# A change to a kernel

A Trainium2 kernel in raw Bass. Each change is traced through the code before it is run; then its result is given, and at the end why.

## The inputs

From the reference program:

~~~python
D_MODEL = 1024
BATCH = 1
SEQ = 256
DEPTH = 1
DEC_BATCH = 8
DEC_SEQ = 1
PAST_LEN = 2048
PAGE_SIZE = 128
D_MIX = D_MODEL
CONV_CH = D_MIX // 2
CONV_WIDTH = 31
GDN_HEADS = 4
GDN_DK = 128
GDN_DV = 128
GDN_QK = GDN_HEADS * GDN_DK
GDN_V = GDN_HEADS * GDN_DV
QKV_CH = 2 * GDN_QK + GDN_V
SHORT_CONV = 4
GDN_CHUNK = 64
N_MEM = 256
X_HEADS = 4
X_HEAD_DIM = D_MODEL // X_HEADS
N_EXPERTS = 32
TOP_K = 4
D_EXPERT = D_MODEL
SWIGLU_LIMIT = 7.0
SWIGLU_ALPHA = 1.702
NORM_EPS = 1e-6
OFF_QKV = 2 * CONV_CH
OFF_Z = OFF_QKV + QKV_CH
OFF_A = OFF_Z + GDN_V
OFF_B = OFF_A + GDN_HEADS
P_IN = OFF_B + GDN_HEADS
kernel_name = 'hymba_conformer_gdn_moe_step'
~~~

The reference program's inputs, by name, type and shape:

~~~text
x_prompt: float32 [1, 256, 1024]
mem_prompt: float32 [1, 256, 1024]
x_sample: float32 [8, 1, 1024]
state_conformer_conv: float32 [1, 8, 30, 512]
state_gdn_conv: float32 [1, 8, 3, 1536]
state_gdn: float32 [1, 8, 4, 128, 128]
cache_mem_k: float32 [1, 8, 256, 4, 256]
cache_mem_v: float32 [1, 8, 256, 4, 256]
w_in: float32 [1, 1024, 3080]
b_glu: float32 [1, 1024]
w_dw: float32 [1, 31, 512]
b_dw: float32 [1, 512]
ln_g: float32 [1, 512]
ln_b: float32 [1, 512]
w_sc: float32 [1, 4, 1536]
a_log: float32 [1, 4]
dt_bias: float32 [1, 4]
g_onorm: float32 [1, 128]
w_out: float32 [1, 1024, 1024]
g_mix: float32 [1, 1024]
g_xattn: float32 [1, 1024]
g_mem: float32 [1, 1024]
w_xq: float32 [1, 1024, 1024]
w_mk: float32 [1, 1024, 1024]
w_mv: float32 [1, 1024, 1024]
w_xo: float32 [1, 1024, 1024]
g_moe: float32 [1, 1024]
w_router: float32 [1, 1024, 32]
b_router: float32 [1, 32]
w_gu: float32 [1, 32, 1024, 2048]
b_gu: float32 [1, 32, 2048]
w_dn: float32 [1, 32, 1024, 1024]
b_dn: float32 [1, 32, 1024]
g_final: float32 [1024]
~~~

## The kernel

This version passes the check below. Parts that the changes do not touch are left out, as marked.

~~~python
import math
from contextlib import ExitStack
import concourse.bass as bass
from concourse import mybir
ALU = mybir.AluOpType
ACT = mybir.ActivationFunctionType
AX = mybir.AxisListType
F32 = mybir.dt.float32
I32 = mybir.dt.int32
# ... lines 10 to 22 stand in the diff
    jobs += [("z", 0), ("tail_g", 2), ("decay_small",)]
    jobs += [("decay_row", 0), ("decay_row", 1), ("beta_row", 0), ("beta_row", 1)]
    jobs += [("l2", f) for f in (4, 5, 6, 7, 0, 1, 2, 3)] + [("z", 1), ("kk", 0), ("kk", 1), ("z", 2)]
    jobs += [("inv_t", 0, 0), ("inv_t", 0, 1)]
# ... lines 27 to 29 left out
    for lv in range(1, levels):
        jobs += turned[lv] + [("inv_x", lv, 0), ("inv_x", lv, 1)]
        jobs += solved[lv] + [("inv_d", lv, 0), ("inv_d", lv, 1)]
        if lv < levels - 1:
            jobs += merged[lv] + [("inv_t", lv, 0), ("inv_t", lv, 1)]
    jobs += [("s_rd",), ("w_neg",), ("v_new", 0), ("mem_t", 0), ("mem_t", 1), ("state", 0), ("o_t", 0), ("s_vrow",)]
    jobs += [("mem_t", 2), ("mem_t", 3), ("v_new", 1), ("mem_t", 4), ("mem_t", 5), ("state", 1), ("o_t", 1)]
    jobs += [("mem_t", 6), ("mem_t", 7), ("mk", 0)]
    jobs += [("s_outer", g) for g in range(sample_groups)]
    jobs += [("mk", 1), ("mk", 2), ("mk", 3)]
    jobs += [("o_norm", h) for h in range(4)] + [("mk_t", j) for j in range(4)]
    jobs += [("ln_mean",), ("mv", 0), ("ln_var",), ("mv", 1)]
    jobs += [("w_out", d) for d in range(8)]
    jobs += [("q_s",), ("x_norm",)] + [("xq", d) for d in range(8)]
    for t in range(2):
        jobs += [("score", t, 0), ("score", t, 1)]
    jobs += [("mv", 2), ("s_score_t",), ("mv", 3)]
    for t in range(2):
        jobs += [("prob_t", t, 0), ("prob_t", t, 1)]
    jobs += [("s_prob_t",)] + [("attn", d) for d in range(4)] + [("s_attn", 0), ("attn", 4), ("attn", 5)]
    jobs += [("s_attn", 1), ("attn", 6), ("attn", 7), ("s_attn_t",)]
    jobs += [("xo", d) for d in range(8)]
# ... lines 52 to 54 left out
def bass_hymba_step(nc, a, outs):
# ... lines 56 to 59 left out
    TP = x_prompt.shape[1]
    TS = x_sample.shape[0]
    T = TP + TS
    D = x_prompt.shape[2]
    KT = D // P
    NT = TP // P
    H = st_gdn.shape[2]
    BH = TS * H
    E = w_gu.shape[1]
    TAPS = w_dw.shape[1]
    HC = TAPS - 1
    SC = w_sc.shape[1]
    HS = SC - 1
    QF = w_sc.shape[2] // P
    CF = w_dw.shape[2] // P
    NMEM = mem_prompt.shape[1]
    XH = cache_k.shape[3]
    XD = cache_k.shape[4]
# ... lines 78 to 85 left out
    ROWS = [(0, 0, P), (1, P, P), (2, TP, TS)]
    with ExitStack() as ctx:
# ... lines 88 to 91 left out
        def sem(name):
            if name not in sems:
                sems[name] = ctx.enter_context(nc.semaphore(name))
            return sems[name]
# ... lines 96 to 101 left out
        def ps(key):
            return bank[job(key) % 8]
        def open_bank(pe, key):
            n = job(key)
            if key not in TAIL and n >= 8:
                pe.wait_ge(sem(f"drained{n % 8}"), n // 8)
# ... lines 108 to 112 left out
        def filled(ins, key):
            ins.then_inc(sem(f"filled{job(key) % 8}"), 1)
        def drained(ins, key):
            ins.then_inc(sem(f"drained{job(key) % 8}"), 1)
        def wait_filled(eng, *key):
            eng.wait_ge(sem(f"filled{job(key) % 8}"), uses(key))
        def wait_drained(eng, *key):
            eng.wait_ge(sem(f"drained{job(key) % 8}"), uses(key))
        ring = sb("ring", [P, 12, 2048])
        region_m = sb("region_m", [P, 8192])
        region_p = sb("region_p", [P, 10560])
        scratch = ring[:, 8:12, :].rearrange("p s n -> p (s n)")
        def carve(base, at, n, dims=None, **sizes):
            v = base[:, at:at + n]
            return v.rearrange(dims, **sizes) if dims else v
        ident = sb("ident", [P, P])
# ... lines 129 to 133 left out
        xT = sb("xT", [P, KT, T])
        hT = sb("hT", [P, KT, T])
        mix = sb("mix", [P, KT, T])
# ... lines 137 to 140 left out
        wab = sb("wab", [P, KT, E])
        iota_s = wab.rearrange("p k n -> p (k n)")[:, 0:2 * SLOTS]
        own_slot = wab.rearrange("p k n -> p (k n)")[:, 2 * SLOTS:2 * SLOTS + E]
        wr = sb("wr", [P, KT, E])
        br_bc = sb("br_bc", [P, E])
        small = sb("small", [P, 512])
# ... lines 147 to 153 stand in the diff
        glu = carve(region_p, 6372, CF * (HC + T), "p (f t) -> p f t", f=CF)
        conv = carve(region_p, 7548, CF * T, "p (f t) -> p f t", f=CF)
        zg = carve(region_p, 8604, H * T, "p (f t) -> p f t", f=H)
        masks = carve(region_p, 9660, LEVELS * P, "p (l n) -> p l n", l=LEVELS)
        short_rows = scratch[0:TS * HS, 0:QF * P]
        short_hist = carve(scratch, 1536, QF * TS * HS, "p (f b j) -> p f b j", f=QF, b=TS)
        mix_sq = mix
# ... lines 161 to 163 left out
        k_bg, v_beta, k_dec, inv_u, intra, q_g = (tiles(region_m, 1024 * i) for i in range(6))
        v_new = tiles(region_m, 6144)
        w_neg = carve(region_m, 7168, 512, "p (h n) -> p h n", h=H)
        state = carve(region_m, 7680, 512, "p (h n) -> p h n", h=H)
# ... lines 168 to 170 left out
        conv_hist = carve(scratch, 6656, CF * TS * HC, "p (f b j) -> p f b j", f=CF, b=TS)
        tail_rows = carve(scratch, 7616, 512)
        tail_g_rows = [conv_rows[0:HS + TS, 0, :], conv_rows[0:HS + TS, 1, :], tail_rows[64:64 + HS + TS, :]]
        memT = carve(region_m, 0, KT * NMEM, "p (c t) -> p c t", c=KT)
        mkT = carve(region_m, 2048, KT * NMEM, "p (c t) -> p c t", c=KT)
        mem_tok = carve(region_p, 3204, 2 * D, "p (t d) -> p t d", t=2)
        mk_tok = carve(region_m, 4096, 2 * D, "p (t d) -> p t d", t=2)
        mv_tok = carve(region_m, 6144, 2 * D, "p (t d) -> p t d", t=2)
# ... lines 179 to 238 left out
        def pcol(name, i):
            return par[:, 0, PR[name] + i:PR[name] + i + 1]
        def dw(tap, f):
            return par[:, 1, tap * CF + f:tap * CF + f + 1]
        ab = small[:, 0:24].rearrange("p (t n) -> p t n", t=3)
        dtb = small[:, 24:28]
        alog = small[:, 28:32]
# ... lines 246 to 265 left out
        x_ss = small[:, 444:447]
        x_rs = small[:, 448:451]
# ... lines 268 to 275 left out
        def cols(w, c0):
            return w[0, :, c0:c0 + 512].rearrange("(k p) n -> p k n", p=P)
        GROUPS = [("qkv", w_in, 1024), ("qkv", w_in, 1536), ("qkv", w_in, 2048), ("z", w_in, 2560),
                  ("glu_b", w_in, 512), ("glu_a", w_in, 0), ("mk", w_mk, 0), ("mk", w_mk, 512),
                  ("mv", w_mv, 0), ("w_out", w_out, 0), ("w_out", w_out, 512), ("xq", w_xq, 0), ("xq", w_xq, 512),
                  ("mv", w_mv, 512), ("xo", w_xo, 0), ("xo", w_xo, 512)]
        LAST = [("qkv", 3), ("qkv", 7), ("qkv", 11), ("z", 3), ("glu_b", 3), ("glu_a", 3), ("mk", 1), ("mk", 3),
                ("mv", 1), ("w_out", 3), ("w_out", 7), ("xq", 3), ("xq", 7), ("mv", 3), ("xo", 3), ("xo", 7)]
        def wslot(g):
            return ring[:, 2 * (g % 4):2 * (g % 4) + 2, :].rearrange("p s n -> p (s n)").rearrange(
                "p (k n) -> p k n", k=KT)
# ... lines 287 to 295 left out
        extra = [v.rearrange("p a b -> p (a b)")[:, 0:2 * D] for v in (hT, mix)]
        def slot_of(n, first):
            return n if first and n <= EXTRA else (n - 1) % NSLOT
        def piece_slot(j):
            if j < 6:
                return ring[:, 2 * j:2 * j + 2, :].rearrange("p s n -> p (s n)")
            return region_m[:, 4096 * (j - 6):4096 * (j - 5)]
        def gu_rows(j, v):
            return extra[v] if j == EXTRA else piece_slot(j)[:, 2 * v * D:2 * (v + 1) * D]
        def landed(q, n):
            return 48 * q + 16 * ((n - 1) // NSLOT + 1)
        def landed_first(n):
            return 32 if n == EXTRA else 16 if n < EXTRA else 16 * ((n - 1) // NSLOT + 1)
        @block.sync
# ... lines 310 to 316 stand in the diff
                    sp.wait_ge(sem("tails_out"), 16 * 8)
                    sp.wait_ge(sem("conv_done"), CF)
                    sp.wait_ge(sem("state_p_out"), 16)
# ... lines 320 to 330 left out
            def param(row0, n, src):
                sp.dma_start(rows[row0:row0 + n, 0, :], src).then_inc(sem("param_in"), 16)
            for g, (_, w, c0) in enumerate(GROUPS):
# ... lines 334 to 336 left out
                if g == 1:
                    for name, w1, n in (("xattn", g_xattn, 8), ("mem", g_mem, 8), ("moe", g_moe, 8),
                                        ("b_glu", b_glu, 8), ("b_dw", b_dw, CF), ("ln_g", ln_g, CF), ("ln_b", ln_b, CF),
                                        ("onorm", g_onorm, 1)):
                        param(PR[name], n, w1[0].rearrange("(c p) -> c p", p=P))
                    param(PR["w_sc"], SC * QF, w_sc[0].rearrange("j (f p) -> (j f) p", p=P))
                    sp.dma_start(rows[0:DW_ROWS, 1, :], w_dw[0].rearrange("j (f p) -> (j f) p", p=P)).then_inc(
                        sem("param_in"), 16)
                if g == 7:
# ... lines 346 to 351 left out
                        wait_drained(sp, "qk", c)
                    sp.dma_start(s_state[1], half[1]).then_inc(sem("s_state_in"), 16)
                    wait_drained(sp, "k_tok", 1)
# ... lines 355 to 361 stand in the diff
                if n < 4:
                    wait_filled(sp, *LAST[12 + n])
                elif n == 4:
# ... lines 365 to 373 left out
            wait_filled(sp, "s_attn_t")
            src = piece_src(EXTRA // PIECES, EXTRA % PIECES)
            for v in range(2):
                sp.dma_start(extra[v], src[:, 2 * v * D:2 * (v + 1) * D]).then_inc(sem(f"piece{EXTRA}"), 16)
# ... lines 378 to 390 left out
            sp.dma_start(g_bc, g_final.rearrange("(o n) -> o n", o=1).to_broadcast([P, D])).then_inc(sem("g_bc_in"), 16)
# ... lines 392 to 398 left out
        def _(pool):
# ... lines 400 to 417 left out
            pool.affine_select(out=tri_strict[:, :], in_=tri_strict[:, :], compare_op=ALU.is_gt, fill=0.0, base=0,
                               pattern=[[1, P]], channel_multiplier=-1).then_inc(sem("const"), 1)
            pool.wait_ge(sem("const"), 1)
# ... lines 421 to 436 left out
            pool.dma_start(o_short_s[0, :, 0:HS - 1, :], st_short[0, :, 1:HS, :]).then_inc(sem("stores"), 16)
            wait_filled(pool, "ab")
# ... lines 439 to 446 left out
            for j in range(3):
                wait_drained(pool, "tail_g", j)
                c0 = j * 512
                pool.dma_start(o_short_p[0, 0, :, c0:c0 + 512], tail_g_rows[j][0:HS, :]).then_inc(sem("tails_out"), 16)
                pool.dma_start(o_short_s[0, :, HS - 1, c0:c0 + 512], tail_g_rows[j][HS:HS + TS, :]).then_inc(
# ... lines 452 to 467 left out
            for b in range(TS):
                if b >= 4:
                    pool.wait_ge(sem("k_used"), b - 3)
                pool.dma_start(q_bc[:, b % 4, :], q_scratch[b:b + 1, :].to_broadcast([P, D])).then_inc(
# ... lines 472 to 478 left out
            pool.dma_start(bias_sb[0:E, :], b_gu[0, :, 0:D]).then_inc(sem("biases_in"), 16)
            pool.dma_start(bias_sb[E:2 * E, :], b_gu[0, :, D:2 * D]).then_inc(sem("biases_in"), 16)
            pool.dma_start(bias_sb[2 * E:3 * E, :], b_dn[0]).then_inc(sem("biases_in"), 16)
            pool.wait_ge(sem("stores"), 32)
        @block.tensor
# ... lines 484 to 494 stand in the diff
            def token_sums(key, sq, s, copies):
                open_bank(pe, key)
                pe.wait_ge(sem(s), 1)
# ... lines 498 to 508 left out
            def narrow(key, w, ready):
                open_bank(pe, key)
                for k in range(KT):
                    ready(k)
                    j = k % 4
                    m = pe.matmul(ps(key)[j * E:(j + 1) * E, 0:T], w[:, k, :], hT[:, k, :], start=(k < 4),
                                  stop=(k >= 4))
                filled(m, key)
            def fold_rows(key, src, n):
                open_bank(pe, key)
                wait_drained(pe, src)
                pe.wait_ge(sem("fold"), 1)
                for t, r0, m in ROWS:
# ... lines 522 to 528 stand in the diff
                              ones[:, :].unsqueeze(1).to_broadcast([P, r, P]), start=True, stop=True)
            pe.wait_ge(sem("ones_set"), 1)
            for key in sorted(JOB, key=JOB.get):
# ... lines 532 to 538 stand in the diff
                    pe.wait_ge(sem("gmix_in"), 16)
                    filled(pe.transpose(ps(key)[:, 0:8], rows[0:8, 0, :], ident[0:8, 0:8]), key)
                elif kind == "param":
                    if key[1] == 0:
                        pe.wait_ge(sem("param_in"), 16 * 10)
# ... lines 544 to 557 stand in the diff
                    pe.wait_ge(sem("short_in"), 16)
                    n = TS * HS
                    for f in range(QF):
                        ins = pe.transpose(ps(key)[:, f * n:(f + 1) * n], short_rows[:, f * P:(f + 1) * P],
                                           ident[0:n, 0:n])
# ... lines 563 to 573 stand in the diff
                    project(key, 4, key[1], hT, T)
                elif kind == "glu_a":
                    project(key, 5, key[1], hT, T)
                elif kind == "decay_small":
# ... lines 578 to 737 left out
                elif kind in ("mk", "mv"):
# ... lines 739 to 741 left out
                    pe.wait_ge(sem(f"group{g % 4}"), 16 * (g // 4 + 1))
# ... lines 743 to 762 left out
                elif kind == "conv_hist":
                    open_bank(pe, key)
                    pe.wait_ge(sem("conv_rows_in"), 16)
                    for u in range(2):
                        f = 2 * key[1] + u
                        for a2 in range(2):
                            c0 = (2 * u + a2) * 120
# ... lines 770 to 772 left out
                elif kind == "tail_g":
                    open_bank(pe, key)
                    for u in range(4):
                        wait_drained(pe, "qkv", 4 * key[1] + u)
# ... lines 777 to 802 left out
                elif kind == "q_s":
                    open_bank(pe, key)
                    for g in (11, 12):
                        pe.wait_ge(sem(f"group{g % 4}"), 16 * (g // 4 + 1))
                    for k in range(KT):
                        pe.wait_ge(sem("h_xattn"), k + 1)
                        for h in range(XH):
                            c0 = (h % 2) * XD
# ... lines 811 to 881 left out
                elif kind == "xo":
                    if key[1] == 0:
                        for d in range(8):
                            wait_drained(pe, "attn", d)
                        wait_drained(pe, "s_attn_t")
# ... lines 887 to 889 left out
                elif kind == "logits":
                    pe.wait_ge(sem("wr_in"), 32)
                    narrow(key, wr, lambda k: pe.wait_ge(sem("h_moe"), k + 1))
                elif kind == "logits_t":
                    fold_rows(key, "logits", E)
                elif kind == "h_tok":
                    t, hf = divmod(key[1], 2)
                    _, r0, m = ROWS[t]
# ... lines 898 to 1019 left out
            def residual_rows(t, hf):
                _, r0, m = ROWS[t]
# ... lines 1022 to 1024 left out
            def scatter_rows(t, stop):
                _, r0, m = ROWS[t]
# ... lines 1027 to 1058 left out
            pe.wait_ge(sem("y_ready"), last + 2)
            for t in range(3):
                scatter_rows(t, True)
        @block.scalar
# ... lines 1063 to 1073 stand in the diff
                ins.then_inc(sem("act_step"), 1)
                act.wait_ge(sem("act_step"), chain[0])
            def ln_exp_table():
                act.preload_act_table_set("natural_log_exp_and_others")
# ... lines 1078 to 1082 left out
            def gain_and_square(kind, d, gain, sq, h_sem, sq_sem):
                wait_drained(act, kind, d)
                act.mul(hT[:, d, :], xT[:, d, :], pcol(gain, d)).then_inc(sem(h_sem), 1)
                act.activation(sq[:, d * T:(d + 1) * T], xT[:, d, :], ACT.Square).then_inc(sem(sq_sem), 1)
            def token_roots(key, n, dst, s, bias):
                wait_filled(act, *key)
                link(act.activation(dst[0:n, :], ps(key)[0:n, 0:6:2], ACT.Ln, bias=eps_t[0:n, 0:1], scale=1.0 / D))
                drained(act.activation(dst[0:n, :], dst[0:n, :], ACT.Exp, scale=-0.5, bias=bias), key)
# ... lines 1091 to 1108 stand in the diff
            load(br_bc, b_router[0:1, :].to_broadcast([P, E]), "wr_in")
            def softplus_parts():
                act.wait_ge(sem("dt_sum"), 1)
                ln_exp_table()
# ... lines 1113 to 1115 left out
                link(act.activation(ealog, alog, ACT.Exp))
                act.activation(eb, ab[:, :, 4:8], ACT.Exp, scale=-1.0).then_inc(sem("softplus"), 1)
            def silu_qkv(f):
                act.wait_ge(sem("qkv_conv"), f + 1)
                act.activation(qkv[:, f, :], qkv[:, f, :], ACT.Silu).then_inc(sem("qkv_silu"), 1)
            def tail_g(j):
                wait_filled(act, "tail_g", j)
                drained(act.copy(tail_g_rows[j], ps(("tail_g", j))[0:HS + TS, :]), ("tail_g", j))
            for f in range(QF):
                wait_filled(act, "qkv", f)
# ... lines 1126 to 1134 stand in the diff
                    for j in range(2):
                        wait_filled(act, "conv_hist", j)
                        drained(act.copy(conv_hist[:, 2 * j:2 * j + 2].rearrange("p f b j -> p (f b j)"),
                                         ps(("conv_hist", j))[:, 0:480]), ("conv_hist", j))
                if f >= 1:
                    silu_qkv(f - 1)
            def z_copy(i):
                wait_filled(act, "z", i)
                drained(act.copy(zg[:, i, :], ps(("z", i))[:, 0:T]), ("z", i))
# ... lines 1144 to 1146 left out
            for f in range(2 * H):
                act.wait_ge(sem("qkv_silu"), f + 1)
                act.activation(mix_sq[:, f, :], qkv[:, f, :], ACT.Square).then_inc(sem("qk_sq"), 1)
# ... lines 1150 to 1157 left out
            for c in range(NT):
                wait_filled(act, "beta_row", c)
                drained(act.copy(beta_row[c].rearrange("p h n -> p (h n)"), ps(("beta_row", c))[:, :]),
# ... lines 1161 to 1172 left out
            wait_drained(act, "param", 0)
# ... lines 1174 to 1180 left out
            for key in order[JOB[("inv_t", 0, 0)]:JOB[("mk", 0)]]:
                if key[0] == "inv_x":
                    lv, c = key[1:]
                    wait_filled(act, *key)
                    drained(act.copy(inv_x[c].rearrange("p h n -> p (h n)"), ps(key)[:, :]), key)
# ... lines 1186 to 1189 left out
                elif key[0] == "tail_c":
                    wait_filled(act, "tail_c")
                    drained(act.copy(tail_rows[0:HC + TS, :], ps(("tail_c",))[0:HC + TS, :]), ("tail_c",))
                elif key[0] == "s_krow":
                    wait_filled(act, "s_krow")
                    drained(act.copy(k_row, ps(("s_krow",))[:, 0:P]), ("s_krow",))
                elif key[0] == "s_decay":
# ... lines 1197 to 1199 left out
                    drained(act.copy(s_beta, ps(("s_decay",))[:, BH:2 * BH]), ("s_decay",))
                elif key[0] == "s_read":
                    m = key[1]
                    wait_filled(act, "s_read", m)
                    drained(act.copy(s_prod[m], ps(("s_read", m))[:, :]), ("s_read", m))
                elif key[0] == "w_neg":
                    wait_filled(act, "w_neg")
                    drained(act.mul(w_neg.rearrange("p h n -> p (h n)"), ps(("w_neg",))[:, :], -1.0), ("w_neg",))
                elif key[0] == "v_new":
                    c = key[1]
                    wait_filled(act, "v_new", c)
                    drained(act.copy(v_new[c].rearrange("p h n -> p (h n)"), ps(("v_new", c))[:, :]), ("v_new", c))
                elif key[0] == "mem_t":
                    c = key[1]
                    wait_filled(act, "mem_t", c)
                    drained(act.mul(memT[:, c, :], ps(("mem_t", c))[:, 0:NMEM], pcol("mem", c)), ("mem_t", c))
# ... lines 1216 to 1221 left out
            for j in range(4):
                hf, t = divmod(j, 2)
                wait_filled(act, "mk", j)
                drained(act.mul(mk_tok[:, t, hf * 512:(hf + 1) * 512], ps(("mk", j))[:, :], m_rs[:, t:t + 1]),
                        ("mk", j))
            wait_drained(act, "s_rd")
            for h in range(H):
                wait_drained(act, "o_t", 1)
                act.activation(mix[:, h, :], mix[:, H + h, :], ACT.Square).then_inc(sem("o_sq"), 1)
            for h in range(H):
                wait_filled(act, "o_norm", h)
                drained(act.activation(mix[:, h, :], ps(("o_norm", h))[:, 0:T], ACT.Ln, bias=eps_t[:, 0:1],
# ... lines 1234 to 1236 left out
            act.activation(mix[:, 0:H, :], mix[:, 0:H, :], ACT.Exp, scale=-0.5).then_inc(sem("o_inv_root"), 1)
            def mv_copy(j):
                hf, t = divmod(j, 2)
                wait_filled(act, "mv", j)
                drained(act.mul(mv_tok[:, t, hf * 512:(hf + 1) * 512], ps(("mv", j))[:, :], m_rs[:, t:t + 1]),
                        ("mv", j))
            for j in range(4):
                wait_filled(act, "mk_t", j)
                drained(act.copy(mkT[:, 2 * j:2 * j + 2, :].rearrange("p a b -> p (a b)"), ps(("mk_t", j))[:, :]),
                        ("mk_t", j))
            wait_drained(act, "ln_mean")
            act.activation(glu[:, :, 0:T], conv, ACT.Square).then_inc(sem("ln_sq"), 1)
# ... lines 1249 to 1253 left out
            for f in range(CF):
                act.activation(mix[:, f, :], conv[:, f, :], ACT.Silu, scale=pcol("ln_g", f),
                               bias=pcol("ln_b", f)).then_inc(sem("mix_conv"), 1)
# ... lines 1257 to 1267 left out
            for d in range(8):
                wait_filled(act, "xq", d)
                drained(act.copy(qT[:, d, :], ps(("xq", d))[:, 0:T]), ("xq", d))
            for t in range(2):
                for hp in range(2):
                    act.wait_ge(sem("neg_max"), 2 * t + hp + 1)
                    for u in range(2):
                        h = 2 * hp + u
                        ins = act.activation(probs[:, t, h, :], ps(("score", t, hp))[:, u * NMEM:(u + 1) * NMEM],
                                             ACT.Exp, scale=x2_rs[:, t:t + 1], bias=nmx[:, 4 * t + h:4 * t + h + 1],
                                             accum_out=ssum[:, 4 * t + h:4 * t + h + 1])
# ... lines 1279 to 1282 left out
            act.activation(s_pr, ps(("s_score_t",))[0:BH, 0:NMEM], ACT.Exp, bias=smx[0:BH, 0:1],
                           accum_out=smx[0:BH, 1:2]).then_inc(sem("s_exp"), 1)
            mv_copy(3)
            for t in range(2):
                for hp in range(2):
                    wait_filled(act, "prob_t", t, hp)
                    drained(act.copy(pT[:, 2 * hp:2 * hp + 2, :, t * P:(t + 1) * P],
# ... lines 1290 to 1292 left out
            drained(act.copy(s_attn_rows, ps(("s_attn", 0))[:, :]), ("s_attn", 0))
# ... lines 1294 to 1296 left out
            drained(act.copy(folded, ps(("logits",))[:, 0:T]), ("logits",))
# ... lines 1298 to 1304 left out
            for i in range(6):
# ... lines 1306 to 1308 left out
                drained(act.mul(h_tok[0:m, t, hf * 512:(hf + 1) * 512].rearrange("p (s v q) -> p s v q", s=2, v=2),
# ... lines 1310 to 1316 left out
            def scatter_matrix(i, n):
                act.wait_ge(sem("scat_t"), i + 1)
                act.copy(scat, bank[n][:, 0:T]).then_inc(sem("scat_sb"), 1)
            def gathered_rows(i):
                act.wait_ge(sem("gathered"), i + 1)
                act.copy(hg_rows, bank[2][:, :]).then_inc(sem("hg_rows_ready"), 1)
# ... lines 1323 to 1334 left out
            def act_columns(i, n):
                act.wait_ge(sem("act_turned"), i + 1)
                act.copy(act_t.rearrange("p c m -> p (c m)"), bank[n][:, :]).then_inc(sem("act_t_ready"), 1)
            with act.Fori(0, last) as i:
# ... lines 1339 to 1344 left out
                act.copy(y_rows, bank[5][:, :]).then_inc(sem("y_ready"), 1)
# ... lines 1346 to 1351 left out
            act.copy(y_rows, bank[5][:, :]).then_inc(sem("y_ready"), 1)
# ... lines 1353 to 1358 left out
            def final_squares(t, hf):
# ... lines 1360 to 1366 left out
                act.activation(squared, ps(("y_t", i))[0:m, :],
                               ACT.Square, accum_out=f_ss[0:m, i:i + 1]).then_inc(sem("f_ss"), 1)
# ... lines 1369 to 1378 left out
        def _(dve):
# ... lines 1380 to 1384 left out
            def add_squares(sq, k, s):
                dve.wait_ge(sem(f"{s}_sq"), k + 1)
                ins = dve.tensor_tensor(sq[:, 0:T], sq[:, 0:T], sq[:, k * T:(k + 1) * T], ALU.add)
# ... lines 1388 to 1390 left out
                    ins.then_inc(sem(f"{s}_sum"), 1)
            dve.memset(u_raw[:, :, 0:HS], 0.0)
            dve.memset(glu[:, :, 0:HC], 0.0)
# ... lines 1394 to 1420 stand in the diff
                sem("fold"), 1)
            wait_drained(dve, "param", 1)
            wait_filled(dve, "short_hist")
            drained(dve.tensor_copy(short_hist.rearrange("p f b j -> p (f b j)"),
                                    ps(("short_hist",))[:, 0:QF * TS * HS]), ("short_hist",))
            wait_drained(dve, "short_hist")
            def decay_inputs():
                wait_filled(dve, "ab")
                drained(dve.tensor_copy(folded, ps(("ab",))[:, 0:T]), ("ab",))
                wait_filled(dve, "ab_t")
                dve.wait_ge(sem("ab_par"), 32)
                dve.tensor_copy(ab[:, 0:2, :], ps(("ab_t",))[:, 0:16].rearrange("p (t n) -> p t n", t=2))
                drained(dve.tensor_copy(ab[0:TS, 2, :], ps(("ab_t",))[0:TS, 16:24]), ("ab_t",))
                wait_drained(dve, "ab_t")
                dve.tensor_tensor(tt_, ab[:, :, 0:4], dtb.unsqueeze(1).to_broadcast([P, 3, H]), ALU.add).then_inc(
                    sem("dt_sum"), 1)
            def conv_short(f):
                wait_drained(dve, "qkv", f)
                for j in range(SC):
                    w = pcol("w_sc", j * QF + f)
                    src = u_raw[:, f, j:j + TP]
                    if j == 0:
                        link(dve.tensor_scalar(qkv[:, f, 0:TP], src, w, None, ALU.mult))
                        link(dve.tensor_scalar(qkv[:, f, TP:T], short_hist[:, f, :, 0], w, None, ALU.mult))
                    elif j < HS:
                        link(dve.scalar_tensor_tensor(out=qkv[:, f, TP:T], in0=short_hist[:, f, :, j], scalar=w,
                                                      in1=qkv[:, f, TP:T], op0=ALU.mult, op1=ALU.add))
                    else:
                        link(dve.scalar_tensor_tensor(out=qkv[:, f, TP:T], in0=u_raw[:, f, HS + TP:HS + T], scalar=w,
# ... lines 1450 to 1472 left out
            for c in range(NT):
                dve.tensor_tensor(inv_x[c], tri[:, :].unsqueeze(1).to_broadcast([P, H, P]),
                                  g_log[:, c, :].unsqueeze(2).to_broadcast([P, H, P]), ALU.mult).then_inc(
                    sem("decay_row"), 1)
            for c in range(NT):
                dve.tensor_tensor(inv_t[c], ident[:, :].unsqueeze(1).to_broadcast([P, H, P]),
                                  beta[:, c, :].unsqueeze(2).to_broadcast([P, H, P]), ALU.mult).then_inc(
# ... lines 1480 to 1501 left out
            def unit_vectors(n, fs):
                dve.wait_ge(sem("inv_len"), n)
                for f in fs:
                    dve.tensor_tensor(qkv[:, f, :], qkv[:, f, :], inv_len[:, f, :], ALU.mult).then_inc(
# ... lines 1506 to 1525 left out
            def conv_some(n):
                for f, j in conv_steps[:n]:
# ... lines 1528 to 1536 left out
                    elif j == TAPS:
                        wait_drained(dve, "conv_hist", f // 2)
# ... lines 1539 to 1546 left out
                    else:
                        dve.tensor_scalar(sample, sample, pcol("b_dw", f), None, ALU.add).then_inc(
# ... lines 1549 to 1555 left out
            for key in order[JOB[("inv_t", 0, 0)]:JOB[("w_neg",)]]:
# ... lines 1557 to 1559 left out
                if key == ("inv_x", 2, 0):
                    dve.tensor_tensor(s_kq.rearrange("p (b h) -> p h b", b=TS), qkv[:, 0:H, TP:T],
                                      qkv[:, H:2 * H, TP:T], ALU.mult).then_inc(sem("s_kq"), 1)
                    dve.tensor_tensor(q_g[1], q_g[1], qkv[:, 0:H, P:2 * P], ALU.mult).then_inc(sem("q_g"), 1)
# ... lines 1564 to 1589 left out
                elif key[0] == "inv_d":
                    lv, c = key[1:]
                    wait_filled(dve, *key)
                    drained(dve.copy_predicated(inv_u[c], masks[:, lv, :].bitcast(U32).unsqueeze(1).to_broadcast(
# ... lines 1594 to 1620 left out
            drained(dve.tensor_tensor(mix[:, H:2 * H, TP:T], s_o.rearrange("p (b h) -> p h b", b=TS),
                                      s_kq.rearrange("p (b h) -> p h b", b=TS), ALU.add), ("s_rd",))
            def o_rows(c):
                wait_filled(dve, "o_t", c)
                drained(dve.tensor_copy(mix[:, H:2 * H, c * P:(c + 1) * P], by_head(("o_t", c))), ("o_t", c))
# ... lines 1626 to 1629 left out
            drained(dve.tensor_tensor(v_blocks, ps(("s_vrow",))[:, 0:P].unsqueeze(1).to_broadcast([P, 8, P]),
# ... lines 1631 to 1653 left out
            dve.scalar_tensor_tensor(out=mix[:, H:2 * H, :], in0=mix[:, H:2 * H, :], scalar=pcol("onorm", 0),
                                     in1=mix[:, 0:H, :], op0=ALU.mult, op1=ALU.mult).then_inc(sem("o_scaled"), 1)
# ... lines 1656 to 1662 left out
            dve.tensor_tensor(conv, conv, rn[:, 0, :].unsqueeze(1).to_broadcast([P, CF, T]), ALU.mult).then_inc(
                sem("ln_scaled"), 1)
            dve.wait_ge(sem("z_silu"), 1)
            dve.tensor_tensor(mix[:, H:2 * H, :], mix[:, H:2 * H, :], zg, ALU.mult).then_inc(sem("mix_gdn"), 1)
            def add_to_x(kind, d):
                wait_filled(dve, kind, d)
                drained(dve.tensor_tensor(xT[:, d, :], xT[:, d, :], ps((kind, d))[:, 0:T], ALU.add), (kind, d))
# ... lines 1670 to 1723 left out
            drained(dve.tensor_tensor(s_attn_rows, s_attn_rows, ps(("s_attn", 1))[:, :], ALU.add), ("s_attn", 1))
            for d in range(6, 8):
                attn_rows(d)
            wait_filled(dve, "s_attn_t")
            v = ps(("s_attn_t",))[:, :].rearrange("p (e u m q b h) -> p e u m q b h", e=2, u=2, m=2, q=2, b=TS)
# ... lines 1729 to 1733 left out
            drained(ins, ("s_attn_t",))
# ... lines 1735 to 1792 left out
            def add_rows(i):
                for n in range(8):
                    d = ADD_ORDER[n]
                    dve.wait_ge(sem("scattered"), 8 * i + (n + 1))
                    dve.tensor_tensor(xT[:, d, :], xT[:, d, :], bank[SCATTER_BANKS[n % 4]][:, 0:T], ALU.add).then_inc(
                        sem("scat_added"), 1)
            def expert_column(e):
                dve.tensor_copy(one_hot, fold[:, bass.ds(e, 1)].to_broadcast([P, SLOTS])).then_inc(sem("one_hot"), 1)
# ... lines 1801 to 1811 left out
            for dst, n in ((last_quad_i, E // UNROLL), (last_item_i, E)):
                dve.tensor_scalar(dst[:, :], cmax[:, 4:5], float(n), -1.0, ALU.mult, ALU.add).then_inc(
# ... lines 1814 to 1828 left out
            with dve.Fori(0, last) as i:
# ... lines 1830 to 1833 left out
                dve.tensor_scalar(posm[:, :, bass.ds(prev, 1)], posm[:, :, bass.ds(prev, 1)], -float(RANKED), None,
                                  ALU.add).then_inc(sem("pos_moved"), 1)
# ... lines 1836 to 1845 left out
            def final_sum(t):
                m = ROWS[t][2]
                dve.wait_ge(sem("f_ss"), 2 * t + 2)
                dve.tensor_tensor(f_sum[0:m, t:t + 1], f_ss[0:m, 2 * t:2 * t + 1], f_ss[0:m, 2 * t + 1:2 * t + 2],
                                  ALU.add).then_inc(sem("f_sum"), 1)
# ... lines 1851 to 1886 left out
~~~

## The check

Each version is built for the chip and then run in the instruction-level simulator with its race detector on. The run must end, and the outputs must be finite and agree with the reference within bounds. A version can fail by a data race, a semaphore race, a deadlock, NaN or inf, wrong values, a read of memory that it has not written, or a refusal by the build. The simulator fills memory that was never written with NaN and refuses most reads of bytes that still belong to an earlier tile. The race detector takes semaphore waits and drains, with what follows from them, as order. Queue order serves between TensorE's matmuls and transposes, except in the row-tile case below; on another engine it does not order a compute instruction's write after an earlier compute instruction's read, whatever the distance. It also counts as data races, when nothing orders them, two engines on one PSUM bank and 32-partition quadrant, reads included; two matmuls from different row tiles of one tiling mode into one bank and quadrant; and two Pool instructions in which different Q7 cores both read or both write the same 16 partitions, the cores being counted from each operand's start partition. A wait on an engine's compute instruction covers its earlier compute instructions. Most reads of SBUF or PSUM bytes last written under another tensor's name are refused, padding included.

## Change 1, to the kernel above

~~~diff
--- before.py
+++ after.py
@@ -10,13 +10,11 @@
 U32 = mybir.dt.uint32
 P = 128
 def pre_moe_jobs(levels, sample_groups):
-    jobs = [("gmix",)] + [("xn_t", c) for c in range(8)]
-    jobs += [("qkv", 0), ("param", 0), ("param", 1), ("short_hist",), ("ab",), ("qkv", 1), ("ab_t",), ("x_t", 0)]
-    for f in range(2, 4):
-        jobs += [("qkv", f), ("x_t", f - 1)]
-    jobs += [("conv_hist", j) for j in range(2)]
+    jobs = [("x_t", c) for c in range(6)] + [("gmix",), ("x_t", 6), ("x_t", 7), ("x_root",)]
+    jobs += [("qkv", 0), ("param", 0), ("param", 1), ("short_hist",), ("ab",), ("qkv", 1), ("ab_t",)]
+    jobs += [("qkv", 2), ("qkv", 3)] + [("conv_hist", j) for j in range(2)]
     for f in range(4, 9):
-        jobs += [("qkv", f), ("x_t", f - 1)]
+        jobs += [("qkv", f)]
         if f == 6:
             jobs += [("tail_g", 0)]
     jobs += [("qkv", 9), ("qkv", 10), ("tail_g", 1), ("qkv", 11)]
@@ -147,7 +145,7 @@
         eps_t = sb("eps_t", [P, 4])
         inv_len = carve(region_m, 0, 2 * H * T, "p (f t) -> p f t", f=2 * H)
         x_tok = carve(region_m, 0, 3 * D, "p (t d) -> p t d", t=3)
-        xn_tok = carve(region_m, 3 * D, 3 * D, "p (t d) -> p t d", t=3)
+        x_sq = carve(region_m, 3 * D, 3 * D, "p (t d) -> p t d", t=3)
         u_raw = carve(region_p, 0, QF * (HS + T), "p (f t) -> p f t", f=QF)
         qkv = carve(region_p, 3204, QF * T, "p (f t) -> p f t", f=QF)
         rows = carve(region_p, 3204, 2 * P, "p (a n) -> p a n", a=2)
@@ -310,7 +308,14 @@
         def _(sp):
             sp.dma_start(x_tok[:, 0, :], x_prompt[0, 0:P, :]).then_inc(sem("x0_in"), 16)
             sp.dma_start(x_tok[0:TS, 2, :], x_sample[:, 0, :]).then_inc(sem("xs_in"), 16)
-            sp.dma_start(x_tok[:, 1, :], x_prompt[0, P:2 * P, :]).then_inc(sem("x1_in"), 16)
+            for k, s in ((0, "group0a"), (4, "group0")):
+                sp.dma_start(wslot(0)[:, k:k + 4, :], w_in[0, k * P:(k + 4) * P, GROUPS[0][2]:GROUPS[0][2] + 512].rearrange(
+                    "(k p) n -> p k n", p=P)).then_inc(sem(s), 16)
+            sp.dma_start(wab[:, :, 0:2 * H], w_in[0, :, 3072:3080].rearrange("(k p) n -> p k n", p=P)).then_inc(
+                sem("wab_in"), 16)
+            sp.dma_start(short_rows, st_short[0].rearrange("b j c -> (b j) c")).then_inc(sem("short_in"), 16)
+            sp.dma_start(dtb, dt_bias[0:1, :].to_broadcast([P, H])).then_inc(sem("ab_par"), 16)
+            sp.dma_start(alog, a_log[0:1, :].to_broadcast([P, H])).then_inc(sem("ab_par"), 16)
             def load_kv(i):
                 if i == 0:
                     sp.wait_ge(sem("s_state_out"), 32)
@@ -355,7 +360,8 @@
                     sp.dma_start(mem_tok, mem_prompt[0].rearrange("(t p) d -> p t d", p=P)).then_inc(sem("mem_in"), 16)
                 if g >= 4:
                     wait_filled(sp, *LAST[g - 4])
-                sp.dma_start(wslot(g), cols(w, c0)).then_inc(sem(f"group{g % 4}"), 16)
+                if g:
+                    sp.dma_start(wslot(g), cols(w, c0)).then_inc(sem(f"group{g % 4}"), 16)
             for i in range(NKV, 2 * TS):
                 load_kv(i)
             for n in (0, 1, 4, 5, 6, 7, 2, 3):
@@ -484,11 +490,16 @@
         def _(pe):
             def project(key, g, f, src, width, ready=None):
                 open_bank(pe, key)
-                pe.wait_ge(sem(f"group{g % 4}"), 16 * (g // 4 + 1))
+                if key == ("qkv", 0):
+                    pe.wait_ge(sem("group0a"), 16)
+                else:
+                    pe.wait_ge(sem(f"group{g % 4}"), 16 * (g // 4 + 1))
                 w = wslot(g)
                 for k in range(KT):
                     if ready is not None:
                         ready(k)
+                    if key == ("qkv", 0) and k == 4:
+                        pe.wait_ge(sem("group0"), 16)
                     m = pe.matmul(ps(key)[:, 0:width], w[:, k, f * P:(f + 1) * P], src[:, k, 0:width],
                                   start=(k == 0), stop=(k == KT - 1))
                 filled(m, key)
@@ -522,7 +533,8 @@
                     ins = pe.matmul(ps(key)[0:m, n * t:n * t + n], folded[:, r0:r0 + m], fold[:, 0:n], start=True,
                                     stop=True)
                 filled(ins, key)
-            BUSY = {("gmix",): 3, ("xn_t", 0): 4, ("s_attn_t",): 1, ("xo", 0): 3}
+            BUSY = {("x_t", 0): (4, 4), ("x_t", 2): (1, 1), ("x_t", 4): (1, 1), ("x_t", 6): (1, 1), ("x_root",): (3, 1),
+                    ("qkv", 0): (4, 1), ("s_attn_t",): (1, 4), ("xo", 0): (3, 4)}
             def stay_busy(dst, n, r=4):
                 for _ in range(n):
                     pe.matmul(dst[:, 0:r * P].rearrange("p (r n) -> p r n", r=r), ones[:, :],
@@ -532,7 +544,7 @@
                 kind = key[0]
                 if key in BUSY:
                     open_bank(pe, key)
-                    stay_busy(ps(key), BUSY[key])
+                    stay_busy(ps(key), *BUSY[key])
                 if kind == "gmix":
                     open_bank(pe, key)
                     pe.wait_ge(sem("const"), 1)
@@ -544,14 +556,22 @@
                     n = PAR_ROWS if key[1] == 0 else DW_ROWS
                     open_bank(pe, key)
                     filled(pe.transpose(ps(key)[:, 0:n], rows[0:n, key[1], :], ident[0:n, 0:n]), key)
-                elif kind in ("xn_t", "x_t"):
+                elif kind == "x_t":
                     c = key[1]
-                    rows_in = xn_tok if kind == "xn_t" else x_tok
-                    open_bank(pe, key)
+                    open_bank(pe, key)
+                    if c == 0:
+                        pe.wait_ge(sem("const"), 1)
                     for t, r0, m in ROWS:
-                        if key == ("xn_t", 0):
-                            pe.wait_ge(sem(f"xn{t}"), 1)
-                        ins = pe.transpose(ps(key)[:, r0:r0 + m], rows_in[0:m, t, c * P:(c + 1) * P], ident[0:m, 0:m])
+                        if c == 0:
+                            pe.wait_ge(sem(("x0_in", "x1_in", "xs_in")[t]), 16)
+                        ins = pe.transpose(ps(key)[:, r0:r0 + m], x_tok[0:m, t, c * P:(c + 1) * P], ident[0:m, 0:m])
+                    filled(ins, key)
+                elif kind == "x_root":
+                    open_bank(pe, key)
+                    pe.wait_ge(sem("x_rs"), 1)
+                    for t, r0, m in ROWS:
+                        ins = pe.matmul(ps(key)[:, r0:r0 + m], x_rs[0:m, t:t + 1].to_broadcast([m, P]),
+                                        ident[0:m, 0:m], start=True, stop=True)
                     filled(ins, key)
                 elif kind == "short_hist":
                     open_bank(pe, key)
@@ -563,11 +583,11 @@
                     filled(ins, key)
                 elif kind == "ab":
                     pe.wait_ge(sem("wab_in"), 16)
-                    narrow(key, wab, lambda k: wait_drained(pe, "xn_t", k))
+                    narrow(key, wab, lambda k: pe.wait_ge(sem("h_mix"), k + 1))
                 elif kind == "ab_t":
                     fold_rows(key, "ab", 2 * H)
                 elif kind == "qkv":
-                    project(key, key[1] // 4, key[1] % 4, hT, T, lambda k: wait_drained(pe, "xn_t", k))
+                    project(key, key[1] // 4, key[1] % 4, hT, T, lambda k: pe.wait_ge(sem("h_mix"), k + 1))
                 elif kind == "z":
                     project(key, 3, key[1], hT, T)
                 elif kind == "glu_b":
@@ -1063,11 +1083,8 @@
         def _(act):
             def load(dst, src, s):
                 act.dma_start(dst, src).then_inc(sem(s), 16)
+            load(x_tok[:, 1, :], x_prompt[0, P:2 * P, :], "x1_in")
             load(rows[PR["mix"]:PR["mix"] + 8, 0, :], g_mix[0].rearrange("(c p) -> c p", p=P), "gmix_in")
-            load(short_rows, st_short[0].rearrange("b j c -> (b j) c"), "short_in")
-            load(dtb, dt_bias[0:1, :].to_broadcast([P, H]), "ab_par")
-            load(alog, a_log[0:1, :].to_broadcast([P, H]), "ab_par")
-            load(wab[:, :, 0:2 * H], w_in[0, :, 3072:3080].rearrange("(k p) n -> p k n", p=P), "wab_in")
             chain = [0]
             def link(ins):
                 chain[0] += 1
@@ -1091,18 +1108,15 @@
                 wait_drained(act, *key)
             ln_exp_table()
             act.wait_ge(sem("x0_in"), 16)
-            act.activation(xn_tok[:, 0, :], x_tok[:, 0, :], ACT.Square, accum_out=x_ss[:, 0:1]).then_inc(
+            act.activation(x_sq[:, 0, :], x_tok[:, 0, :], ACT.Square, accum_out=x_ss[:, 0:1]).then_inc(
                 sem("x_ss"), 1)
             act.wait_ge(sem("const"), 1)
             act.wait_ge(sem("x_ss"), 3)
             link(act.activation(x_rs, x_ss, ACT.Ln, bias=eps_t[:, 0:1], scale=1.0 / D))
             act.activation(x_rs, x_rs, ACT.Exp, scale=-0.5).then_inc(sem("x_rs"), 1)
-            act.wait_ge(sem("x_rs"), 1)
-            act.mul(xn_tok[:, 1, :], x_tok[:, 1, :], x_rs[:, 1:2]).then_inc(sem("xn1"), 1)
-            wait_drained(act, "gmix")
-            for c in range(1, 8, 2):
-                wait_filled(act, "xn_t", c)
-                drained(act.mul(hT[:, c, :], ps(("xn_t", c))[:, 0:T], pcol("mix", c)), ("xn_t", c))
+            for c in range(2, 8):
+                wait_filled(act, "x_t", c)
+                drained(act.copy(xT[:, c, :], ps(("x_t", c))[:, 0:T]), ("x_t", c))
             load(conv_rows[0:120, :, :], st_conf[0].rearrange("b j c -> (b j) c").rearrange("(a p) c -> p a c", a=2),
                  "conv_rows_in")
             load(wr, w_router[0].rearrange("(k p) n -> p k n", p=P), "wr_in")
@@ -1126,9 +1140,6 @@
                 drained(act.copy(u_raw[:, f, HS:HS + T], ps(("qkv", f))[:, 0:T]), ("qkv", f))
                 if f == 1:
                     softplus_parts()
-                if 1 <= f <= 8:
-                    wait_filled(act, "x_t", f - 1)
-                    drained(act.copy(xT[:, f - 1, :], ps(("x_t", f - 1))[:, 0:T]), ("x_t", f - 1))
                 if f in (6, 10):
                     tail_g(f // 4 - 1)
                 if f == 4:
@@ -1394,27 +1405,30 @@
             dve.memset(ab, 0.0)
             link(dve.memset(x_ss[:, 2:3], 1.0))
             dve.wait_ge(sem("xs_in"), 16)
-            dve.tensor_tensor_reduce(xn_tok[0:TS, 2, :], x_tok[0:TS, 2, :], x_tok[0:TS, 2, :], 1.0, 0.0, ALU.mult,
+            dve.tensor_tensor_reduce(x_sq[0:TS, 2, :], x_tok[0:TS, 2, :], x_tok[0:TS, 2, :], 1.0, 0.0, ALU.mult,
                                      ALU.add, x_ss[0:TS, 2:3]).then_inc(sem("x_ss"), 1)
             dve.wait_ge(sem("x1_in"), 16)
-            dve.tensor_tensor_reduce(xn_tok[:, 1, :], x_tok[:, 1, :], x_tok[:, 1, :], 1.0, 0.0, ALU.mult, ALU.add,
+            dve.tensor_tensor_reduce(x_sq[:, 1, :], x_tok[:, 1, :], x_tok[:, 1, :], 1.0, 0.0, ALU.mult, ALU.add,
                                      x_ss[:, 1:2]).then_inc(sem("x_ss"), 1)
             dve.memset(rn[:, 0, 0:2 * P], 0.0).then_inc(sem("pad_zero"), 1)
             wait_filled(dve, "gmix")
             drained(dve.tensor_copy(par[:, 0, 0:8], ps(("gmix",))[:, 0:8]), ("gmix",))
+            for c in range(2):
+                wait_filled(dve, "x_t", c)
+                drained(dve.tensor_copy(xT[:, c, :], ps(("x_t", c))[:, 0:T]), ("x_t", c))
             wait_drained(dve, "gmix")
-            dve.wait_ge(sem("x_rs"), 1)
-            dve.tensor_scalar(xn_tok[:, 0, :], x_tok[:, 0, :], x_rs[:, 0:1], None, ALU.mult).then_inc(sem("xn0"), 1)
-            dve.tensor_scalar(xn_tok[0:TS, 2, :], x_tok[0:TS, 2, :], x_rs[0:TS, 2:3], None, ALU.mult).then_inc(
-                sem("xn2"), 1)
             def param(i):
                 n0, n = (8, PAR_ROWS) if i == 0 else (0, DW_ROWS)
                 wait_filled(dve, "param", i)
                 drained(dve.tensor_copy(par[:, i, n0:n], ps(("param", i))[:, n0:n]), ("param", i))
-            for c in range(0, 8, 2):
-                wait_filled(dve, "xn_t", c)
-                drained(dve.tensor_scalar(hT[:, c, :], ps(("xn_t", c))[:, 0:T], pcol("mix", c), None, ALU.mult),
-                        ("xn_t", c))
+            wait_filled(dve, "x_root")
+            for c in range(8):
+                wait_drained(dve, "x_t", c)
+                ins = dve.scalar_tensor_tensor(out=hT[:, c, :], in0=xT[:, c, :], scalar=pcol("mix", c),
+                                               in1=ps(("x_root",))[:, 0:T], op0=ALU.mult, op1=ALU.mult)
+                ins.then_inc(sem("h_mix"), 1)
+            dve.wait_ge(sem("h_mix"), 8)
+            drained(dve.memset(x_ss[:, 2:3], 0.0), ("x_root",))
             param(0)
             param(1)
             dve.tensor_reduce(fold, ident[:, :].rearrange("p (c n) -> p n c", n=E), AX.X, ALU.add).then_inc(
~~~

### Trace

1. Hunks in order.
 a. Job list: `xn_t` is gone, `x_t` 0-7 leads, and `x_root` is new. Banks move from `qkv 0` on.
 b. `xn_tok` becomes `x_sq`, same bytes (`region_m` 3072-6143).
 c. SP: group 0 is split over `group0a`/`group0`; SP gains the wab, short, dtb and alog loads and loses x1.
 d. The group loop skips g=0.
 e. `project` waits for the two halves in `qkv 0`.
 f. `BUSY` holds (n, r) pairs.
 g. PE: `x_t` takes `x_tok`; `x_root` is a matmul of broadcast `x_rs`.
 h. `ab`/`qkv` wait on `h_mix`.
 i. ACT: x1 load, Square into `x_sq`, copies of `x_t` 2-7, late copies removed.
 j. DVE: reduces into `x_sq`, copies `x_t` 0-1, eight `scalar_tensor_tensor` into `hT`, and a memset that drains `x_root`.

2. Numbering: x_t 0-5 are jobs 0-5, gmix 6, x_t6 7, x_t7 8, x_root 9, qkv0 10, param0 11, param1 12, short_hist 13, ab 14, qkv1 15, ab_t 16, qkv2 17, qkv3 18, conv_hist 19-20, qkv4 21. Banks are these mod 8. The old prefix had 9 jobs plus eight late `x_t`; the new one has 10, so later jobs fall by 7 and each later bank moves by one.

3. Does the start deadlock? x_t7 (bank 0) waits `drained0` >= 1, given by DVE's copy of x_t0. DVE reaches that after `wait_filled(dve, "gmix")`. gmix is job 6, before x_t7 on PE, and needs only `const` and `gmix_in`, an ACT load that waits for nothing. x_root (bank 1) waits `drained1` >= 1 from DVE's x_t1 copy, then `x_rs`. ACT produces `x_rs` after `x_ss` reaches 3: one from its Square, two from DVE reduces placed before the gmix wait. No circle.

4. Next trips: qkv0 (bank 2) needs x_t2 drained by ACT, then `h_mix` 1 to 8. DVE gives those after x_root is filled and `wait_drained(dve, "x_t", c)` passes; for c=7 that is `drained0` >= 2, from ACT's last copy. ACT's copies wait only on x_t fills. ab (bank 6) needs gmix drained; qkv1 (bank 7) x_t6; ab_t (bank 0) x_t7; qkv2 (bank 1) `drained1` >= 2, the x_root memset. That memset waits only `h_mix` 8. The sequence proceeds.

5. Middle: conv_hist 0/1 take banks 3/4 after param0/1. qkv9 is job 27, bank 3, and needs conv_hist 0 drained, which ACT does at `if f == 4`. tail_g0 is job 24, bank 0, after ab_t. tail_g1 is 29, bank 5, after qkv4. tail_g2 is 32, bank 0, after tail_g0, which ACT copies at f=6. Removing the x_t copies removes no drain still awaited, since no x_t job remains there.

6. Are the inputs of the transposes ready? At c=0 PE waits `const` and, by t, `("x0_in", "x1_in", "xs_in")[t]`. All three are met before c=1. Row counts are 128, 128 and 8 (`TS`), and the identity slice follows m. `stay_busy` reads `ones` after `ones_set`. Its widths are 512 or 128 fp32 columns, within a bank.

7. Do the filler matmuls spoil a result? They leave bits set in the bank. Real work follows with `start=(k == 0)` in `qkv 0`, `start=True` in `x_root`, and a transpose in `x_t`. The Trainium skill's PSUM page says such a first matmul clears the bits and overwrites. x_root writes three disjoint column ranges, each complete in one matmul, so clearing by a later one loses nothing already summed. All K start at partition 0, so there are no different row tiles. Closed.

8. Is the x_root arithmetic right? The stationary `x_rs[0:m, t:t+1]` spread to [m, 128] against `ident[0:m, 0:m]` gives out[p, j] = x_rs[j, t] on all 128 partitions. hT = xT · g_mix · root, which equals the former product. The operands are fp32 SBUF, the output PSUM. The vector op has SBUF in0, an SBUF [P,1] scalar and one PSUM input, which meets the one-PSUM-input rule. All start at partition 0.

9. Does `pcol("mix", c)` see written data? `par[:, 0, 0:8]` is written at gmix and followed by `wait_drained(dve, "gmix")`. xT 0-1 are DVE's own and xT 2-7 ACT's; every one has a `wait_drained` before its read, own-engine ones included. ACT no longer waits gmix, but its printed `pcol` uses come after `wait_drained(act, "param", 0)`, a later DVE instruction.

10. Can the final memset of `x_ss[:, 2:3]` race with ACT's Ln read? Ln is linked, then Exp increments `x_rs`, PE waits it, fills x_root, and DVE waits that fill. The earlier DVE write to that column reached ACT through `x_ss` 3. The memset also follows `dve.wait_ge(sem("h_mix"), 8)`, so its drain covers all reads of bank 1. Closed both ways.

11. PSUM overlap: DVE reads banks 6, 0, 1 while ACT reads 2-5, 7 and then 0. ACT's bank 0 use is job 8, filled only after DVE's drain of job 0. PE's bank 2 filler waits for `drained2`. No shared bank without order.

12. Weights: `group0a` and `group0` each get 16 and fill k 0-3 and 4-7. `qkv 0` waits the first, then `group0` at k==4. qkv1-3 wait `group0` >= 16 on the same PE after both waits. g=4 overwrites the slot after `wait_filled(sp, *LAST[0])` = qkv3, and its count on `group0` becomes 32 as `16 * (g // 4 + 1)` asks. No count is displaced.

13. Moved loads: `short_rows` is scratch (ring 8-11), away from slot 0. `short_in`, `wab_in` and `ab_par` keep totals 16, 16 and 32. `dtb`/`alog` are columns 24-31, beside the `ab` memset at 0-23. Former loads had no wait in front either, and each reader still waits its semaphore. ACT's read of `alog` follows `dt_sum`, which follows `ab_par` 32.

14. Region reuse: `x_sq` is only written; its three writers are covered by `x_ss` 3 before ACT goes on. `x_tok` is last read by x_t7's transposes, earlier than before; `inv_len` on those bytes follows the qkv work. hT is now all DVE's; ACT rewrites it in `gain_and_square` after a DVE drain and PE's consumption.

15. Bank shift downstream: printed users go through `ps(key)`, `uses` and `open_bank`. The expert loop names fixed banks (`bank[2]`, `bank[5]`, `SCATTER_BANKS`) and `TAIL` keys skip `open_bank`; the lines defining `TAIL`, the job numbers there and those waits are left out. Nothing printed shows a clash, though this is where a shift by one bank could show.

16. Weighing: no printed fault stands. The riskiest new access is DVE's read of the x_root bank beside PE's reuse for qkv2; `drained(dve.memset(x_ss[:, 2:3], 0.0), ("x_root",))` after the `h_mix` 8 wait closes it. The remaining doubt is the unseen tail bank mapping. The forecast is a pass.

Verdict before the run: it passes the check (chance of passing: 77 in 100).

### Result

The version passed the check. It also gave the right result on a Trainium2 chip.

## Why change 1 passed

A near version failed with a data race:

~~~text
RaceCondition: Single-core race (core 0)
READ(ident) without proper synchronization with prior op WRITE(ident) which is Pool instruction #18, but this READ is only synchronized with Pool instructions through #5.
Prior Instruction I-448 :  PL TensorScalarAffineSelect out=[dt.float32@ident_set:[[128, 128], [1, 128]]] in=[R[Pool_val_1065353216_449], dt.float32@ident_set:[[128, 128], [1, 128]]] base=0 pattern=[[-1, 128]] channel_multiplier=1 compare_op=AluOpType.not_equal fill_value=nan 
[cut]
~~~

From that version to this one:

~~~diff
--- before.py
+++ after.py
@@ -560,4 +560,6 @@
                     c = key[1]
                     open_bank(pe, key)
+                    if c == 0:
+                        pe.wait_ge(sem("const"), 1)
                     for t, r0, m in ROWS:
                         if c == 0:
~~~

The change puts the transposes of `x_t` 0 to 5 ahead of `gmix`. In the kernel before the change `gmix` was the first printed user of `ident`, and its `pe.wait_ge(sem("const"), 1)` stood in front. The new first user is `pe.transpose(..., ident[0:m, 0:m])` in `("x_t", 0)`, so the order with Pool's building of `ident` must move up too. The lines `if c == 0:` and `pe.wait_ge(sem("const"), 1)` do that.

The near version lacks only these lines. Its message says a READ of `ident` is synchronized with Pool only through #5, while Pool's `TensorScalarAffineSelect` writing `ident` is #18. The message does not print the reader; likely it is a transpose of `("x_t", 0)`. The waits on `x0_in`, `x1_in` and `xs_in` concern DMA loads and say nothing of Pool.

With the wait, `const` is raised by Pool's `affine_select` on `tri_strict`, and by the check's rule a wait on an engine's compute instruction covers its earlier compute instructions. The pass shows that #18 is covered; the line that emits it is left out. PE's later reads follow in its queue. The rule comes from the check and the message; the general need for cross-engine semaphores is also in the Trainium skill's big-picture page.

The trace in hindsight. The forecast was right. Step 6 holds the deciding fact, "At c=0 PE waits `const`", but treats it as one input among several. It never says that `ident` comes from Pool, or that moving `x_t` before `gmix` made this wait necessary; step 16 ranks the `x_root` drain as the riskiest access instead. That drain was checked soundly, yet no run shown tests its absence.

The recount agrees: 10 prefix jobs, later jobs lower by 7, banks up by one, `qkv 9` at job 27 on bank 3.

Step 15 rested on left-out lines for `TAIL` and the fixed banks; the pass settles that doubt for this version.

To carry over. When a reorder gives an engine a new first reader of a constant that another engine builds, check that the semaphore wait for the constant stands before that reader, not only before the old first one.
